# A change to a kernel

A Trainium2 kernel in Tile. Each change is traced through the code before it is run; then its result is given, and at the end why.

## The inputs

From the reference program:

~~~python
D_MODEL = 1024
BATCH = 1
SEQ = 256
DEPTH = 2
GRID_W = 64
CTX_LEN = 256
HEAD_DIM = 64
N_MIXERS = 4
GROUP_W = D_MODEL // N_MIXERS
ROPE_THETA = 10000.0
EPS = 1e-6
NEG_INF = -1e30
SWA_HEADS = GROUP_W // HEAD_DIM
SWA_KV_HEADS = SWA_HEADS // 2
SWA_WINDOW = 128
SWA_BLOCK = 128
GDN_HEADS = GROUP_W // HEAD_DIM
GDN_DK = HEAD_DIM
GDN_DV = HEAD_DIM
GDN_CONV = 5
GDN_CHUNK = 64
MLA_HEADS = GROUP_W // HEAD_DIM
MLA_Q_RANK = D_MODEL // 4
MLA_KV_RANK = D_MODEL // 8
MLA_NOPE = HEAD_DIM
MLA_ROPE = HEAD_DIM // 2
MLA_V = HEAD_DIM
MLA_BLOCK = 128
RET_HEADS = GROUP_W // HEAD_DIM
RET_DK = HEAD_DIM
RET_DV = HEAD_DIM
RET_CHUNK = 64
D_FF = 7 * D_MODEL // 2
N_EXPERTS = 8
TOP_K = 2
D_IN = sum(PROJ_SIZES)
kernel_name = 'hybrid_parallel_head_diffusion_trunk'
~~~

The reference program's inputs, by name, type and shape:

~~~text
x: float32 [1, 256, 1024]
c: float32 [1, 1024]
ctx: float32 [1, 256, 1024]
c_ctx: float32 [1024]
w_mod: float32 [2, 1024, 6144]
b_mod: float32 [2, 6144]
norm1: float32 [2, 1024]
norm2: float32 [2, 1024]
w_in: float32 [2, 1024, 2992]
w_out: float32 [2, 1024, 1024]
swa_sink: float32 [2, 4]
gdn_conv: float32 [2, 5, 768]
gdn_a_log: float32 [2, 2, 4]
gdn_dt_bias: float32 [2, 2, 4]
gdn_norm: float32 [2, 64]
mla_q_norm: float32 [2, 256]
mla_kv_norm: float32 [2, 128]
mla_w_q_up: float32 [2, 256, 384]
mla_w_kv_up: float32 [2, 128, 512]
ret_log_decay: float32 [2, 2, 4]
ret_norm: float32 [2, 256]
ffn_w_gate: float32 [1, 1024, 3584]
ffn_w_up: float32 [1, 1024, 3584]
ffn_w_down: float32 [1, 3584, 1024]
moe_router: float32 [1, 1024, 8]
moe_w_gate: float32 [1, 8, 1024, 3584]
moe_w_up: float32 [1, 8, 1024, 3584]
moe_w_down: float32 [1, 8, 3584, 1024]
final_norm: float32 [1024]
~~~

## The kernel

This version passes the check below. Parts that the changes do not touch are left out, as marked.

~~~python
from contextlib import ExitStack
import numpy as np
import concourse.bacc
import concourse.bass as bass
import concourse.bass_utils
import concourse.tile as tile
from concourse import mybir
from concourse._compat import with_exitstack
F32 = mybir.dt.float32
F32R = mybir.dt.float32r
I32 = mybir.dt.int32
AF = mybir.ActivationFunctionType
OP = mybir.AluOpType
AX = mybir.AxisListType
PSUM = bass.MemoryType.PSUM
D = 1024
KD = 8
# ... lines 18 to 25 left out
ROWN = sum(n for _, n in ROWS)
COLS = (("norm1", 8), ("norm2", 8), ("b_mod", 48), ("mla_q_norm", 2), ("mla_kv_norm", 1), ("gdn_conv", 30))
COLN = sum(n for _, n in COLS)
# ... lines 29 to 32 left out
CSTN = sum(n for _, n in CST)
CST2N = sum(n for _, n in CST2)
def shape_constants():
# ... lines 36 to 52 left out
    for nm, rot in (("h", 64), ("m", 32)):
        nf = rot // 4
        inv = np.float32(10000.0) ** (-np.arange(nf, dtype=np.float32) / np.float32(nf))
# ... lines 56 to 59 left out
        sg = np.repeat(np.array([-1.0, 1.0, -1.0, 1.0]), nf)
# ... lines 61 to 64 left out
    return np.ascontiguousarray(np.concatenate([c[n] for n, _ in CST + CST2], 1).astype(np.float32))
# ... lines 66 to 70 left out
def tile_backbone(ctx: ExitStack, tc: tile.TileContext, x, ctxs, cT, w_mod, w_in, w_out, w_q_up, w_kv_up,
                  fg, fu, fd, router, mg, mu, md, rows, cols, cst, fnorm, out, dbg=None):
# ... lines 73 to 75 left out
    cp = ctx.enter_context(tc.tile_pool(name="cp", bufs=1))
    ct = cp.tile([128, KD, 2], F32, name="ct")
    nc.sync.dma_start(ct, cT)
    cs = cp.tile([128, CSTN], F32, name="cs")
    C = {}
# ... lines 81 to 99 left out
    sp = ctx.enter_context(tc.tile_pool(name="sp", bufs=2))
    hp = ctx.enter_context(tc.tile_pool(name="hp", bufs=1))
    px = ctx.enter_context(ExitStack())
    raw = px.enter_context(tc.tile_pool(name="raw", bufs=5))
    spl = px.enter_context(tc.tile_pool(name="spl", bufs=3))
    up = px.enter_context(tc.tile_pool(name="up", bufs=1))
    pp = px.enter_context(tc.tile_pool(name="pp", bufs=1, space=PSUM))
    lp = px.enter_context(tc.tile_pool(name="lp", bufs=1))
    kp = px.enter_context(tc.tile_pool(name="kp", bufs=1))
    mp = px.enter_context(tc.tile_pool(name="mp", bufs=1))
    class Thread:
        def __init__(self, psum, sbuf):
            self.psum, self.sbuf = psum, sbuf
        def ps(self, name="acc"):
            return pp.tile([128, 512], F32, name=name, tag=self.psum[0], bufs=self.psum[1])
# ... lines 115 to 127 stand in the diff
        return ap.rearrange("p (h d) -> p h d", h=h)
    def rsq(th, src, n):
        y = small(th, n, "rsq_y")
        t = small(th, n, "rsq_t")
        V.tensor_scalar(y.bitcast(I32), src.bitcast(I32), 1, None, op0=OP.logical_shift_right)
        V.tensor_scalar(y.bitcast(I32), y.bitcast(I32), -1, 0x5F3759DF, op0=OP.mult, op1=OP.add)
        for _ in range(3):
            V.tensor_tensor(t, y, y, op=OP.mult)
            V.scalar_tensor_tensor(t, t, -0.5, src, op0=OP.mult, op1=OP.mult)
            V.scalar_tensor_tensor(y, t, 1.5, y, op0=OP.add, op1=OP.mult)
        return y
    def mm3(o_ap, lhs, rhs, start, stop, skip=False):
        lh, ll = lhs
        rh, rl = rhs
# ... lines 142 to 148 stand in the diff
            for c0, c1 in ranges:
                nc.sync.dma_start(r[:, :, w:w + c1 - c0], w2d[r0 + a * 128:r0 + a * 128 + 256, c0:c1].rearrange(
                    "(k p) c -> p k c", p=128))
                w += c1 - c0
            for j in range(2):
                hi = spl.tile([128, 512], F32R, name="hi", tag="hi")
                lo = spl.tile([128, 512], F32R, name="lo", tag="lo")
                with soon():
# ... lines 157 to 164 stand in the diff
                              w2d[a * 128:a * 128 + 512, c0:c0 + 256].rearrange("(k p) c -> p k c", p=128))
            for j in range(2):
                hi = spl.tile([128, 512], F32R, name="hi", tag="hi")
                lo = spl.tile([128, 512], F32R, name="lo", tag="lo")
                with soon():
# ... lines 170 to 187 stand in the diff
            tsplit(hi, lo, src)
            self.t.append((hi, lo))
        def get(self, k, a=slice(0, 256)):
            o = (k % 2) * 256
            return tuple(x[:, o + a.start:o + a.stop] for x in self.t[k // 2])
    def silu2(dst, src, n):
        th = ST.sh("th", n)
        S.activation(th, src, AF.Tanh, scale=0.5)
        V.scalar_tensor_tensor(dst, th, 1.0, src, op0=OP.add, op1=OP.mult)
    dp_ = ctx.enter_context(tc.tile_pool(name="dp", bufs=1, space=bass.MemoryType.DRAM))
    gated = dp_.tile([8, 128], F32, name="gated")
    def dram(t, pat, off=0):
        t = t[:, :]
        return bass.AP(tensor=t.tensor, offset=t.offset + off, ap=[list(p) for p in pat])
    H = {}
    for s in "cx":
        for t in range(2):
            H[s, t] = hp.tile([128, D], F32, name=f"h_{s}{t}")
# ... lines 206 to 208 left out
    sct = cp.tile([128, KD, 32], F32, name="sct")
    V.memset(sct, 0.0)
    th0 = cp.tile([128, KD, 2], F32, name="th0")
    S.activation(th0, ct, AF.Tanh, scale=0.5)
    V.scalar_tensor_tensor(th0, th0, 1.0, ct, op0=OP.add, op1=OP.mult)
    V.tensor_scalar(sct[:, :, 0:2], th0, 0.5, None, op0=OP.mult)
    MOD = [cp.tile([128, 48, 2], F32, name=f"mod{l}") for l in range(2)]
    def mod_part(l, n, a, p, k0, k1):
        r = raw.tile([128, 2, 512], F32, name="raw", tag="raw")
        nc.sync.dma_start(r, w_mod[l, a * 256:(a + 1) * 256, n * 512:(n + 1) * 512].rearrange(
            "(k p) c -> p k c", p=128))
        for j in range(2):
            k = a * 2 + j
            for g in range(4):
                T.matmul(p[32 * g:32 * g + 32, 0:128], sct[:, k, :], r[:, j, g * 128:(g + 1) * 128],
                         start=k == k0, stop=k == k1, skip_group_check=True)
    def mod_out(l, n, row):
        q = ps("modc")
        T.transpose(q[:, 0:128], row, ident)
        V.tensor_tensor(MOD[l][:, 4 * n:4 * n + 4, :], hv(q[:, 0:128])[:, :, 0:2],
# ... lines 229 to 235 stand in the diff
                then()
            row = short("modrow", 128)
            S.copy(row, p[:, 0:128])
# ... lines 239 to 264 stand in the diff
    def gate_rows(scratch, col, factor, p, rr, dst):
        c = small(ST, 8, "gcol")
        V.tensor_scalar(c, col, factor, None, op0=OP.mult)
        T.transpose(p[0:8, 0:128], c, ident)
        V.tensor_copy(rr, p[0:8, 0:128])
        nc.sync.dma_start(scratch[:, :], rr)
        nc.sync.dma_start(dst, dram(scratch, [[0, 128], [1, D]]))
    def gate_tile(l, kind, s, factor, apart=False):
        need_mod(l, 2 * kind + 1)
        g = (mp if apart else lp).tile([128, D], F32, name="gate", tag="kvt" if apart else "gate")
        gate_rows(gated, modcol(l, kind, s), factor, ps("gatep"), short("gate8", 128)[0:8], g)
        return g
    def add_residual(s, t, cc, p, gt):
        with soon():
            tmp = short("rtmp")
            V.tensor_tensor(tmp, p, gt[:, cc], op=OP.mult)
            V.tensor_tensor(H[s, t][:, cc], H[s, t][:, cc], tmp, op=OP.add)
    def norm_rows(s):
        ss = small(ST, 4, "ss")
        for t in range(2):
            for n in range(2):
                junk = NT.sh("junk")
                S.activation(junk, H[s, t][:, n * 512:(n + 1) * 512], AF.Square,
                             accum_out=ss[:, n * 2 + t:n * 2 + t + 1])
        ms = small(ST, 2, "ms")
        V.tensor_tensor(ms, ss[:, 0:2], ss[:, 2:4], op=OP.add)
        V.tensor_scalar(ms, ms, 1.0 / D, EPS, op0=OP.mult, op1=OP.add)
        return rsq(ST, ms, 2)
    def scale_col(l, nm, kind, s):
        scl = small(ST, 8, "scl")
        for a in (slice(0, 4), slice(4, 8)):
# ... lines 296 to 308 stand in the diff
                V.tensor_scalar(hn[:, t * 256:(t + 1) * 256], H[s, t][:, k2 * 256:(k2 + 1) * 256], r[:, t:t + 1], None,
                                op0=OP.mult)
            p = ps("utp")
            for j in range(2):
                for t in range(2):
                    T.transpose(p[:, j * 256 + t * 128:j * 256 + t * 128 + 128],
                                hn[:, t * 256 + j * 128:t * 256 + (j + 1) * 128], ident)
            for j in range(2):
                k = 2 * k2 + j
                V.tensor_scalar(p[:, j * 256:(j + 1) * 256], p[:, j * 256:(j + 1) * 256], scl[:, k:k + 1],
                                sh[:, k:k + 1], op0=OP.mult, op1=OP.add)
            U.add(p)
        return U
    def rope(src, nh, t, kind, th=None):
# ... lines 323 to 326 left out
        th = th or ST
        t1 = hv(th.sh("rope1", n), nh)
        t2 = th.sh("rope2", n)
# ... lines 330 to 337 left out
    def put_mix(s, t, k0):
        if (s, t) not in MIX:
            MIX[s, t] = lp.tile([128, D], F32, name="mix", tag=f"mix{t}")
        return MIX[s, t][:, k0 * 128:k0 * 128 + 256]
    def attend(th, tp, s, t, score_fn, nk, v_fn, scale, sink, k0):
# ... lines 343 to 346 left out
        for h in range(4):
# ... lines 348 to 351 left out
            if sink is not None:
# ... lines 353 to 355 left out
            p = th.sh("p", nk)
            S.activation(p, sc, AF.Exp, bias=nms[:, c], scale=scale, accum_out=den[:, c])
            if sink is not None:
# ... lines 359 to 363 left out
            pt = tp.ps("pt")
            for kt in range(nk // 128):
                T.transpose(pt[:, kt * 128:(kt + 1) * 128], p[:, kt * 128:(kt + 1) * 128], ident)
            pT = tp.sh("pT", nk)
            S.copy(pT, pt[:, :nk])
            po = sc
            for kt in range(nk // 128):
                T.matmul(po[:, 0:64], pT[:, kt * 128:(kt + 1) * 128], v_fn(h, kt), start=kt == 0,
                         stop=kt == nk // 128 - 1)
            V.tensor_scalar(o[:, h * 64:(h + 1) * 64], po[:, 0:64], rd[:, c], None, op0=OP.mult)
    STA = {}
    def swa_in(s, full):
        if s == "c":
            STA["kT"] = kp.tile([128, 512], F32, name="kTa", tag="kTa")
            STA["v"] = kp.tile([128, 4, 128], F32, name="va", tag="va")
        kT, v = STA["kT"], STA["v"]
        off = 0 if s == "c" else 2
        if full:
            STA["qT"] = kp.tile([128, 2, 256], F32, name="qTa", tag="qTa")
        def use(t, src):
            ka = slice((off + t) * 128, (off + t + 1) * 128)
            if not full:
                S.copy(v[:, off + t, :], src[:, 128:256])
                k = short("k", 128)
                S.copy(k, src[:, 0:128])
                p = ps("qkt")
# ... lines 390 to 393 left out
            qk = short("qk", 384)
# ... lines 395 to 403 left out
            p = ps("qkt")
# ... lines 405 to 409 left out
    def swa(th, tp, l, s):
# ... lines 411 to 413 left out
        nk = 512 if s == "x" else 256
        for t in range(2):
            def score(h, t=t):
                g, r = divmod(h, 2)
                p = th.ps("sca")
                rr = slice(g * 64, g * 64 + 64)
                T.matmul(p[:, :nk], qT[rr, r, t * 128:(t + 1) * 128], kT[rr, :nk], start=True, stop=True)
# ... lines 421 to 424 left out
                return p[:, :nk]
            attend(th, tp, s, t, score, nk, lambda h, kt: v[:, kt, (h // 2) * 64:(h // 2) * 64 + 64], 0.125, nsink, 0)
    STC = {}
    def mla_in(l, s, full, c0):
        if s == "c":
            STC["kT"] = kp.tile([96, 4, 512], F32, name="kTm", tag="kTm")
            STC["v"] = kp.tile([128, 4, 256], F32, name="vm", tag="vm")
        kT, vm = STC["kT"], STC["v"]
        if full:
            STC["qT"] = kp.tile([96, 4, 256], F32, name="qTm", tag="qTm")
# ... lines 435 to 442 left out
        def use(t, src):
            if t == 0:
                load()
            n = c0 + 160
            cp_ = ST.sh("pm", n)
            S.copy(cp_, src[:, 0:n])
            return lambda: prep(t, cp_)
        def prep(t, src):
            wkv, wq = W["kv"], W.get("q")
            cq = src[:, 0:256] if full else None
            ckv, kr = src[:, c0:c0 + 128], src[:, c0 + 128:c0 + 160]
            ms = small(AT, 2, "mlams")
            junk = AT.sh("junk", 256)
# ... lines 456 to 463 left out
            cn = AT.sh("cn")
# ... lines 465 to 467 left out
            kk = hv(AT.sh("kk", 384))
# ... lines 469 to 473 left out
            p = AT.ps("cnt")
# ... lines 475 to 478 left out
            cT_ = AT.sh("cT", 384)
# ... lines 480 to 483 left out
            pkv = AT.ps("pkv")
# ... lines 485 to 488 left out
            pk = AT.ps("pk")
# ... lines 490 to 494 left out
            pq = AT.ps("pq")
# ... lines 496 to 498 left out
            qq = hv(AT.sh("qq", 384))
# ... lines 500 to 505 left out
            pq2 = AT.ps("pq2")
# ... lines 507 to 510 left out
    def mla(th, tp, s):
        qT, kT, vm = STC["qT"], STC["kT"], STC["v"]
        nk = 512 if s == "x" else 256
        for t in range(2):
            def score(h, t=t):
                p = th.ps("scm")
                T.matmul(p[:, :nk], qT[:, h, t * 128:(t + 1) * 128], kT[:, h, :nk], start=True, stop=True)
                return p[:, :nk]
            attend(th, tp, s, t, score, nk, lambda h, kt: vm[:, kt, h * 64:(h + 1) * 64], 96.0 ** -0.5, None, 4)
    STD = {}
    def ret_tables(l):
        lg = small(ST, 8, "lg")
        S.activation(lg, R[l]["ret_log_decay"], AF.Exp)
        V.tensor_scalar(lg, lg, -1.0, None, op0=OP.mult)
        d = short("dist", 384)
        G.iota(d, pattern=[[1, 384]], base=-128, channel_multiplier=-1, allow_small_or_imprecise_dtypes=True)
        TL = mp.tile([128, 4, 384], F32, name="TL", tag="TL")
        for h in range(4):
            dp, dm = short("dp", 384), short("dm", 384)
            V.tensor_scalar(dp, d, 0.0, None, op0=OP.max)
            V.tensor_scalar(dm, d, -1.0, 0.0, op0=OP.mult, op1=OP.max)
            S.activation(dp, dp, AF.Exp, scale=lg[:, h:h + 1])
            S.activation(dm, dm, AF.Exp, scale=lg[:, 4 + h:5 + h])
            V.scalar_tensor_tensor(dp, d, 0.0, dp, op0=OP.is_ge, op1=OP.mult)
            V.scalar_tensor_tensor(dm, d, 0.0, dm, op0=OP.is_le, op1=OP.mult)
            V.tensor_tensor(TL[:, h], dp, dm, op=OP.add)
            V.tensor_scalar(TL[:, h], TL[:, h], 0.125, None, op0=OP.mult)
        dk = mp.tile([128, 2, 4, 2], F32, name="dk", tag="dk")
        dq = mp.tile([128, 2, 4, 2], F32, name="dq", tag="dq")
        lgv = lg.rearrange("p (f h) -> p h f", f=2)
        for dst, (b0, m0), (b1, m1) in ((dk, (255, -1), (0, 1)), (dq, (1, 1), (256, -1))):
            ex = small(ST, 4, "ex")
            exv = ex.rearrange("p (t f) -> p t f", t=2)
            for f, (b, m) in enumerate(((b0, m0), (b1, m1))):
                for t in range(2):
                    G.iota(exv[:, t, f:f + 1], pattern=[[0, 1]], base=b + m * 128 * t, channel_multiplier=m,
                           allow_small_or_imprecise_dtypes=True)
            for t in range(2):
                V.tensor_tensor(dst[:, t], lgv, bc(exv[:, t], 1, 4), op=OP.mult)
            S.activation(dst, dst, AF.Exp)
        V.tensor_scalar(dk, dk, 0.125, None, op0=OP.mult)
        STD.update(TL=TL, dk=dk, dq=dq)
    def ret_in(s, full):
        if full:
            STD["kT"] = mp.tile([128, 2, 256], F32, name="kTr", tag="kTr")
            STD["v"] = mp.tile([128, 2, 256], F32, name="vret", tag="vret")
        if s == "c":
            STD["pS"] = AT.ps("retS")
            STD["S"] = mp.tile([128, 2, 128], F32, name="rS", tag="rS")
        def use(t, src):
            k = short("kr", 256)
            if s == "x":
                t1, t2 = rope(hv(src[:, 0:256]), 4, t, "h")
                V.tensor_tensor(hv(k), t1, t2, op=OP.add)
            else:
                S.copy(k, src[:, 0:256])
            if full:
                S.copy(STD["v"][:, t], src[:, 256:512])
                p = ps("krt")
                for j in range(2):
                    T.transpose(p[:, j * 128:(j + 1) * 128], k[:, j * 128:(j + 1) * 128], ident)
                S.copy(STD["kT"][:, :, t * 128:(t + 1) * 128], hv(p[:, 0:256], 2))
            if s == "c":
                dv = short("dv").rearrange("p (h f d) -> p h f d", h=4, f=2)
                for f in range(2):
                    V.tensor_tensor(dv[:, :, f, :], hv(src[:, 256:512]), bc(STD["dk"][:, t, :, f], 2, 64), op=OP.mult)
                for h in range(4):
                    j, b = divmod(h, 2)
                    T.matmul(STD["pS"][b * 64:b * 64 + 64, j * 128:(j + 1) * 128], k[:, h * 64:(h + 1) * 64],
                             dv[:, h].rearrange("p f d -> p (f d)"), start=t == 0 and j == 0, stop=t == 1,
                             skip_group_check=True)
                if t == 1:
                    S.copy(STD["S"], hv(STD["pS"][:, 0:256], 2))
        return use
    def ret_qg(s):
        STD["qT"] = mp.tile([128, 2, 256], F32, name="qTr", tag="qTr")
        STD["g"] = mp.tile([128, 2, 256], F32, name="gr", tag="gr")
        def use(t, src):
            q = short("qr", 256)
# ... lines 590 to 595 left out
            p = ps("qrt")
# ... lines 597 to 600 left out
    def gate_in(dst, src, normrow):
        g = short("g", 256)
        silu2(g, src, 256)
        V.scalar_tensor_tensor(hv(dst), hv(g), 0.5, normrow, op0=OP.mult, op1=OP.mult)
    def ret(th, s):
        qT, kT, v = STD["qT"], STD["kT"], STD["v"]
        po = th.ps("reto")
        for kt in range(2):
            pp = []
            for b in range(2):
                pb = th.ps("retsc")
# ... lines 612 to 615 left out
                w = th.sh("retp")
                V.tensor_tensor(hv(w, 2), hv(pb, 2), STD["TL"][:, b::2, 128 - 128 * kt:384 - 128 * kt], op=OP.mult)
                pp.append(w)
            for t in range(2):
                for h in range(4):
                    j, b = divmod(h, 2)
                    T.matmul(po[:, t * 256 + h * 64:t * 256 + h * 64 + 64],
                             pp[b][:, j * 256 + t * 128:j * 256 + t * 128 + 128], v[:, kt, h * 64:(h + 1) * 64],
                             start=kt == 0 and t == 0 and h == 0, stop=kt == 1, skip_group_check=True)
        oc = th.sh("oc")
        ov = hv(oc, 8)
        src = po
        if s == "x":
            for t in range(2):
                d = th.sh("inter").rearrange("p (b j f d) -> p b j f d", b=2, j=2, f=2)
                for b in range(2):
                    pi = th.ps("retx")
# ... lines 633 to 648 left out
    def gn_out(th, s, oc, g, k0):
        ov = hv(oc, 8)
        sq = th.sh("sq")
# ... lines 652 to 659 left out
    def layer_rows(l):
        STD["rn"] = hv(R[l]["ret_norm"])
        STB["gn"] = bc(R[l]["gdn_norm"], 1, 4)
        ea = mp.tile([128, 16], F32, name="ea", tag="ea")
        for t in range(2):
            S.activation(hv(ea, 2)[:, :, t * 4:t * 4 + 4], hv(R[l]["gdn_a_log"], 2), AF.Exp)
        STB["ea"] = ea
    STB = {}
# ... lines 668 to 675 left out
    DIRS = (("tri_f", "neg_f", "lv_f"), ("tri_r", "neg_r", "lv_r"))
    def conv(l, sq, f, src):
        cv = CL[l]["gdn_conv"][:, f * 5:f * 5 + 5]
        y = short("y", 256)
# ... lines 680 to 685 left out
    def gdn_gate(l, s, full):
        STB["ab"] = mp.tile([128, 2, 16], F32, name="ab", tag="ab")
        if full:
            STB["g"] = mp.tile([128, 2, 256], F32, name="gg", tag="gg")
# ... lines 690 to 698 left out
    def gdn_decay(l):
# ... lines 700 to 719 left out
        g = mp.tile([128, 2, 2, 4], F32, name="gdec", tag="gdec")
# ... lines 721 to 724 left out
        be = mp.tile([128, 16], F32, name="be", tag="be")
        S.activation(be, bb, AF.Exp, scale=-1.0)
        V.tensor_scalar(be, be, 1.0, None, op0=OP.add)
        V.reciprocal(be, be)
        pr = GT[1].ps("grow")
# ... lines 730 to 732 left out
        grow = hv(GT[1].sh("grow", 256)[0:8], 2)
        V.tensor_copy(grow, hv(pr[0:8, 0:256], 2))
        DQ.dma_start(dram(rowd, [[128, 8], [1024, 2], [1, 128]]), grow)
        pc = GT[0].ps("gcum")
# ... lines 737 to 740 left out
        gc = mp.tile([128, 16], F32, name="gc", tag="gc")
        V.tensor_copy(gc, pc[:, 0:16])
        el = mp.tile([128, 16], F32, name="el", tag="el")
        V.tensor_tensor(el, pc[:, 16:32], gc, op=OP.subtract)
        S.activation(el, el, AF.Exp)
        eg = mp.tile([128, 16], F32, name="eg", tag="eg")
        S.activation(eg, gc, AF.Exp)
        neg = mp.tile([128, 16], F32, name="neg", tag="neg")
# ... lines 749 to 751 left out
        et2 = mp.tile([128, 2, 2, 2], F32, name="et2", tag="et2")
# ... lines 753 to 758 left out
        for t in range(2):
            for d in range(2):
                ET = mp.tile([128, 512], F32, name="ET", tag=f"ET{d}", bufs=2)
# ... lines 762 to 769 left out
    def gdn(l, s, full):
        sq = STB["sq"]
        kv = mp.tile([128, 2, 512], F32, name="kvt", tag="kvt")
        ss = small(GT[0], 16, "gss")
        for t in range(2):
            jk = GT[t].sh("jk")
            pk = GT[t].ps("kvp")
# ... lines 777 to 781 left out
            if full:
                pq = GT[t].ps("qp")
# ... lines 784 to 794 left out
        if full:
            rq = mp.tile([128, 8], F32, name="rq", tag="rq")
            V.tensor_scalar(rq, rr[:, 0:8], 0.125, None, op0=OP.mult)
        bp = mp.tile([128, 2, 2, 4], F32, name="bp", tag="bp")
        rk2 = small(GT[0], 8, "rk2")
        V.tensor_tensor(rk2, rk, rk, op=OP.mult)
        V.tensor_tensor(bp, STB["be"].rearrange("p (t d h) -> p t d h", t=2, d=2), bc(hv(rk2, 2), 2, 2), op=OP.mult)
        bpe = mp.tile([128, 2, 2, 4], F32, name="bpe", tag="bpe")
# ... lines 803 to 808 left out
        for t in range(2):
            ts_ = slice(t * 128, t * 128 + 128)
            for d in range(2):
                sysA[t, d] = hv(mp.tile([128, 512], F32, name="A", tag=f"A{d}", bufs=2))
            for b in range(2):
                gq = GT[t].ps("gq")
                rows_ = slice(b * 64, b * 64 + 64)
                for j in range(2):
                    T.matmul(gq[:, j * 256:j * 256 + 128], sq[rows_, 2 + j, ts_], sq[rows_, 2 + j, ts_], start=True,
                             stop=True)
                    if full:
                        T.matmul(gq[:, j * 256 + 128:j * 256 + 256], sq[rows_, 2 + j, ts_], sq[rows_, j, ts_],
                                 start=True, stop=True)
                for d in range(2):
                    ET = att[t, d]
                    for j in range(2):
                        h = 2 * j + b
                        V.scalar_tensor_tensor(sysA[t, d][:, h], ET[:, h], bp[:, t, d, h:h + 1],
                                               gq[:, j * 256:j * 256 + 128], op0=OP.mult, op1=OP.mult)
                    if full:
                        V.tensor_tensor(ET[:, b::2, :], ET[:, b::2, :], hv(gq, 2)[:, :, 128:256], op=OP.mult)
            for d in range(2):
                DQ.dma_start(mats(sysd, d * 2 + t), sysA[t, d])
        def gh(d, n):
            return mp.tile([128, 256], F32, name=n, tag=f"gh{d}", bufs=3)
# ... lines 834 to 852 left out
        def inverse(t, d, rs_):
            A, lv, q = sysA[t, d], C[DIRS[d][2]], d * 2 + t
            DT = rs_.big("DT")
            DD = rs_.big("DD")
            DT, DD = hv(DT), hv(DD)
            DQ.dma_start(DD, mats(invd, q))
            DQ.dma_start(DT, mats(invt, q))
            for li, sz in enumerate(LV):
                o_ = 0 if d == 0 else sz
                dv = DD.rearrange("p h (n w) -> p h n w", w=2 * sz)[:, :, :, o_:o_ + sz]
                p1 = rs_.ps("inv1")
                for h in range(4):
                    T.matmul(p1[:, h * 64:(h + 1) * 64], A[:, h], dv[:, h], start=True, stop=True)
                t1 = hv(rs_.half("t1"))
                V.tensor_tensor(t1, hv(p1[:, 0:256]), bc(lv[:, li * 64:(li + 1) * 64], 1, 4), op=OP.mult)
                p2 = rs_.ps("inv2")
                for h in range(4):
                    T.matmul(p2[:, h * 64:(h + 1) * 64], DT[:, h], t1[:, h], start=True, stop=True)
                V.tensor_tensor(dv, dv, p2[:, 0:256].rearrange("p (h n w) -> p h n w", h=4, w=sz), op=OP.subtract)
                pt = rs_.ps("dtr")
                for h in range(4):
                    T.transpose(pt[:, h * 128:(h + 1) * 128], DD[:, h], ident)
                S.copy(DT.rearrange("p h c -> p (h c)"), pt)
            r0, r1 = (slice(0, 64), slice(64, 128))[::1 if d == 0 else -1]
            p1 = rs_.ps("top1")
            for h in range(4):
                T.matmul(p1[r1, h * 64:(h + 1) * 64], A[r0, h, r1], DD[r0, h, r0], start=True, stop=True,
# ... lines 880 to 882 left out
            p2 = rs_.ps("top2")
            for h in range(4):
                T.matmul(p2[r0, h * 64:(h + 1) * 64], t1[r1, h], DT[r1, h, r1], start=True, stop=True,
                         skip_group_check=True)
            S.copy(DT[r0, :, r1], hv(p2[r0, 0:256]))
            return DT
        oacc = mp.tile([128, 2, 256], F32, name="oacc", tag="oacc") if full else None
        touched = set()
        def scan(step, d, DT, at, rs_):
            t = step if d == 0 else 1 - step
            ts_ = slice(t * 128, t * 128 + 128)
            st = STB.get(("s", d)) if not (s == "c" and step == 0) else None
            if st is not None:
                rv = hv(rs_.half("rv"))
                qs = hv(rs_.half("qs")) if full else None
                kq = rs_.ps("kq")
                for j in range(2):
                    T.matmul(kq[:, j * 128:j * 128 + 128], sq[:, 2 + j, ts_], st[:, j], start=True, stop=True)
                    if full:
                        T.matmul(kq[:, 256 + j * 128:384 + j * 128], sq[:, j, ts_], st[:, j], start=True, stop=True)
# ... lines 903 to 909 left out
            py = rs_.ps("py")
            for h in range(4):
                T.matmul(py[:, h * 64:(h + 1) * 64], DT[:, h], rv[:, h], start=True, stop=True)
# ... lines 913 to 918 left out
            if not (s == "x" and step == 1):
                pd = rs_.ps("pd")
# ... lines 921 to 926 left out
                for b in range(2):
                    q = slice(b * 64, b * 64 + 64)
                    if st is None:
                        V.tensor_copy(ns[q, :, q], hv(pd[q, 0:128], 2))
                        continue
                    for j in range(2):
                        V.scalar_tensor_tensor(ns[q, j, q], st[q, j, q], et2[q, t, d, j:j + 1],
                                               pd[q, j * 64:(j + 1) * 64], op0=OP.mult, op1=OP.add)
                STB["s", d] = ns
            if full:
                po = rs_.ps("go")
                for h in range(4):
                    T.matmul(po[:, h * 64:(h + 1) * 64], at[:, h], vk[:, h], start=True, stop=True)
                oa = hv(oacc[:, t])
                if st is not None:
# ... lines 942 to 949 left out
        class Res:
            pass
        def res(d):
            r_ = Res()
            r_.ps = GT[d].ps
            r_.big = lambda n: mp.tile([128, 512], F32, name=n, tag=f"{n}{d}")
            r_.half = lambda n: gh(d, n)
            return r_
        for step in range(2):
            for d in range(2):
                t = step if d == 0 else 1 - step
                rs_ = res(d)
                DT = inverse(t, d, rs_)
                scan(step, d, DT, att[t, d], rs_)
        if full:
            of = oacc.rearrange("p t c -> p (t c)")
            V.tensor_tensor(hv(of, 8), hv(of, 8), bc(rq, 2, 64), op=OP.mult)
# ... lines 967 to 982 stand in the diff
                if nxt:
                    later.append(nxt)
            for f in later:
                f()
            later.clear()
# ... lines 988 to 999 stand in the diff
        def gdn_groups():
            tok([(1280, 1552)], gdn_gate(l, s, True))
            feat(2, 4)
            feat(0, 2)
            yield
        def ret_groups():
            tok([(2224, 2736)], ret_in(s, True))
            tok([(1968, 2224), (2736, 2992)], ret_qg(s))
            yield
        def att_groups():
            tok([(1552, 1968)], mla_in(l, s, True, 256))
            yield
            tok([(0, 512)], swa_in(s, True))
            yield
# ... lines 1014 to 1021 stand in the diff
        def groups():
            for g in order:
# ... lines 1024 to 1030 stand in the diff
            for j in range(2):
                for t in range(2):
                    T.transpose(p[:, j * 256 + t * 128:j * 256 + t * 128 + 128],
                                MIX[s, t][:, (2 * k2 + j) * 128:(2 * k2 + j + 1) * 128], ident)
# ... lines 1035 to 1045 stand in the diff
        with soon():
# ... lines 1047 to 1080 stand in the diff
    def tapT(name, s):
        if name in dbg:
            for t in range(2):
                nc.sync.dma_start(dbg[name][t * 128:(t + 1) * 128], H[s, t])
    def tapM(name, s):
        if name in dbg:
            for t in range(2):
                nc.sync.dma_start(dbg[name][t * 128:(t + 1) * 128], MIX[s, t])
    def first_loads():
        nc.sync.dma_start(cs, cst[:, 0:CSTN])
        nc.sync.dma_start(cl, cols)
        load_stream("c")
        STN["c"] = norm_rows("c")
    nc.sync.dma_start(rw, bass.AP(tensor=rows.tensor, offset=rows.offset, ap=[[0, 128], [ROWN, 2], [1, ROWN]]))
    layer_rows(0)
    ret_tables(0)
    mod(0, [0, 2, 1, 3], first_loads)
    zero = short("zero")
    V.memset(zero, 0.0)
    for t in (invd, invt):
        for w in range(4):
            nc.sync.dma_start(t[:, w * 512:(w + 1) * 512], zero)
        nc.sync.dma_start(t[:, 2048:2064], zero[:, 0:16])
    STATE = [[mp.tile([128, 2, 128], F32, name=f"st{d}{i}", tag=f"st{d}{i}") for i in range(2)] for d in range(2)]
# ... lines 1105 to 1113 stand in the diff
    ret(AT, "c")
    mla(AT, AT, "c")
    swa(AT, AT, 0, "c")
    tapM("m_c0", "c")
    load_stream("x")
    g = proj(0, "x", "rga")
    for _ in range(3):
        next(g)
    outproj(0, "c")
    for _ in g:
        pass
    gdn(0, "x", True)
    ret(AT, "x")
    mla(AT, AT, "x")
# ... lines 1128 to 1149 stand in the diff
    g = proj(1, "x", "gra")
    next(g)
    with soon():
        gdn(1, "x", True)
    next(g)
    ret(AT, "x")
# ... lines 1156 to 1164 stand in the diff
    px.close()
    ep = ctx.enter_context(tc.tile_pool(name="ep", bufs=1, reuse_waits="tile"))
    er = ctx.enter_context(tc.tile_pool(name="er", bufs=8, side="right", reuse_waits="tile"))
    er2 = ctx.enter_context(tc.tile_pool(name="er2", bufs=2, side="right", reuse_waits="tile"))
    es_ = ctx.enter_context(tc.tile_pool(name="es", bufs=7, reuse_waits="tile"))
    ew = ctx.enter_context(tc.tile_pool(name="ew", bufs=6, reuse_waits="tile"))
    eg = ctx.enter_context(tc.tile_pool(name="eg", bufs=2, reuse_waits="tile"))
    pgu = ctx.enter_context(tc.tile_pool(name="pgu", bufs=4, space=PSUM, reuse_waits="tile"))
    pdn = ctx.enter_context(tc.tile_pool(name="pdn", bufs=2, space=PSUM, reuse_waits="tile"))
    ptr = ctx.enter_context(tc.tile_pool(name="ptr", bufs=2, space=PSUM, reuse_waits="tile"))
    def pt_(name):
        return ptr.tile([128, 512], F32, name=name, tag="tr")
    def pg_(name):
        return pgu.tile([128, 512], F32, name=name, tag="gu")
    def sh_(name):
        return ew.tile([128, 512], F32, name=name, tag="w")
    def norm_rows2():
        ss = small(ST, 4, "ss")
# ... lines 1183 to 1186 left out
        ms = small(ST, 2, "ms")
        V.tensor_tensor(ms, ss[:, 0:2], ss[:, 2:4], op=OP.add)
        V.tensor_scalar(ms, ms, 1.0 / D, EPS, op0=OP.mult, op1=OP.add)
        return rsq(ST, ms, 2)
# ... lines 1191 to 1197 left out
    hn = [ep.tile([128, D], F32, name=f"hn{t}", tag=f"hn{t}") for t in range(2)]
# ... lines 1199 to 1203 left out
    rt = ep.tile([128, KD, NE], F32, name="rt", tag="rt")
    nc.sync.dma_start(rt, router.rearrange("(k p) e -> p k e", p=128))
    plg = pg_("plg")
    for k2 in range(4):
# ... lines 1208 to 1217 left out
        for j in range(2):
            k = 2 * k2 + j
            for t in range(2):
                T.matmul(plg[:, t * 8:t * 8 + 8], u[:, j * 256 + t * 128:j * 256 + t * 128 + 128], rt[:, k, :],
                         start=k == 0 and t == 0, stop=k == KD - 1, skip_group_check=True)
# ... lines 1223 to 1272 left out
    fa = [ep.tile([128, D], F32, name=f"fa{t}", tag=f"fa{t}") for t in range(2)]
    nslab = [0]
    def wsl(w2d, r0, c0):
# ... lines 1276 to 1279 left out
        q.dma_start(rr_, w2d[r0:r0 + 512, c0:c0 + 512].rearrange("(k p) c -> p k c", p=128))
# ... lines 1281 to 1286 left out
    def gather(e, rnd):
        oh = sh_("oh")
        for t in range(2):
            o_ = oh[:, t * 128:(t + 1) * 128]
            if rnd:
                rk_ = small(ST, 1, "rk_")
# ... lines 1293 to 1296 left out
        hi = eg.tile([128, KD, 128], F32R, name="xhi", tag="xhi")
        lo = eg.tile([128, KD, 128], F32R, name="xlo", tag="xlo")
# ... lines 1299 to 1318 left out
    def part(xs, w, e, f):
        hi, lo = xs[:2]
        p = pg_("gu")
        for a in range(2):
            for j, wh, wl in wsl(w[e], a * 512, f * 512):
                k = a * 4 + j
                mm3(p, (hi[:, k], lo[:, k]), (wh, wl), k == 0, k == KD - 1)
        return p
    def hidden(pg, pu):
        th = sh_("eth")
        with soon():
            S.activation(th, pg, AF.Tanh, scale=0.5)
            V.scalar_tensor_tensor(th, th, 1.0, pg, op0=OP.add, op1=OP.mult)
            V.tensor_tensor(th, th, pu, op=OP.mult)
        return th
    def turn(th):
        with soon():
# ... lines 1336 to 1343 left out
    def down(pdo, h2, e, f):
        hh, hl = h2
        for n in range(2):
            for j, wh, wl in wsl(md[e], f * 512, n * 512):
                mm3(pdo[n], (hh[:, j], hl[:, j]), (wh, wl), f == 0 and j == 0, f == NF - 1 and j == 3)
    def scatter(pdo, ohT, e, first):
        y = eg.tile([128, D], F32, name="y", tag="y")
# ... lines 1351 to 1361 left out
    def experts(rnd):
        prev, nxt, acc = None, gather(0, rnd), None
        for e in range(NE):
            xs = nxt
            for f in range(NF):
                pg = part(xs, mg, e, f)
                h2 = turn(prev[0]) if prev else None
                pu = part(xs, mu, e, f)
                th = hidden(pg, pu)
                if f == NF - 2 and e + 1 < NE:
                    nxt = gather(e + 1, rnd)
                if prev:
                    acc = finish(prev, h2, acc, rnd)
                prev = (th, e, f, xs[2])
        finish(prev, turn(prev[0]), acc, rnd)
    def finish(prev, h2, acc, rnd):
        _, e, f, ohT = prev
        if f == 0:
            acc = [pdn.tile([128, 512], F32, name="pd", tag="pd") for _ in range(2)]
        down(acc, h2, e, f)
        if f == NF - 1:
            scatter(acc, ohT, e, rnd == 0 and e == 0)
        return acc
    gt = ep.tile([128, D], F32, name="g2t", tag="g2t")
    gate_rows(gated, modcol(1, 5, "x"), 1.0, pt_("gatep"), sh_("gate8")[0:8, 0:128], gt)
# ... lines 1387 to 1390 left out
    for t in range(2):
        V.tensor_tensor(fa[t], fa[t], gt, op=OP.mult)
        V.tensor_tensor(H["x", t], H["x", t], fa[t], op=OP.add)
    fn = eg.tile([128, D], F32, name="fn", tag="y")
    nc.sync.dma_start(fn, bass.AP(tensor=fnorm.tensor, offset=fnorm.offset, ap=[[0, 128], [1, D]]))
# ... lines 1396 to 1399 left out
def layout(**inp):
# ... lines 1401 to 1409 left out
    for k, n in (("fg", "ffn_w_gate"), ("fu", "ffn_w_up"), ("fd", "ffn_w_down"), ("router", "moe_router"),
# ... lines 1411 to 1423 left out
def kernel(**inputs):
# ... lines 1425 to 1428 left out
    o = nc.dram_tensor("out_0_dram", (256, D), F32, kind="ExternalOutput").ap()
# ... lines 1430 to 1433 left out
    return np.asarray(r.results[0]["out_0_dram"]).reshape(1, 256, D)
~~~

## The check

Each version is built for the chip and then run in the instruction-level simulator with its race detector on. The run must end, and the outputs must be finite and agree with the reference within bounds. A version can fail by a data race, a semaphore race, a deadlock, NaN or inf, wrong values, a read of memory that it has not written, or a refusal by the build. The simulator fills memory that was never written with NaN and refuses most reads of bytes that still belong to an earlier tile. Tile gives a tile its slot at its first write; tiles of one tag take their slots in the order in which the code first writes them, while other ready work may be reordered; a deadlock over slots is found when the kernel is built.

## Change 1, to the kernel above

~~~diff
--- before.py
+++ after.py
@@ -115,13 +115,24 @@
         def sh(self, name, n=512, dtype=F32):
             pool = mp if self in GT else lp
             return pool.tile([128, 512], dtype, name=name, tag=self.sbuf[0], bufs=self.sbuf[1])[:, :n]
-    ST = Thread(("acc", 4), ("sw", 7))
+    class Long(Thread):
+        run, alone = 0, True
+        def acc(self, n=2):
+            return [pp.tile([128, 512], F32, name="acc", tag=f"a{self.run}", bufs=2) for _ in range(n)]
+        def done(self):
+            self.run ^= 1
+        def ps(self, name):
+            b = 1 - self.run
+            if self.alone:
+                self.done()
+            return pp.tile([128, 512], F32, name=name, tag=f"a{b}", bufs=2)
+    ST = Long(None, ("sw", 7))
     AT = Thread(("am", 2), ("aw", 4))
-    NT = Thread(("acc", 4), ("nw", 2))
+    NT = Thread(None, ("nw", 2))
     GT = [Thread((f"g{d}", 1), (f"gw{d}", 1)) for d in range(2)]
     def small(th, n, name):
         return sp.tile([128, n], F32, name=name, tag=f"{th.sbuf[0]}s{n}", bufs=6 if n == 32 else 10 if n < 16 else 14)
-    short, ps, pa = ST.sh, ST.ps, ST.ps
+    short, ps = ST.sh, ST.ps
     def soon():
         return tc.high_priority(offset=6000)
     def hv(ap, h=4):
@@ -142,7 +153,7 @@
         T.matmul(o_ap, lh, rh, start=start, stop=False, skip_group_check=skip)
         T.matmul(o_ap, lh, rl, start=False, stop=False, skip_group_check=skip)
         T.matmul(o_ap, ll, rh, start=False, stop=stop, skip_group_check=skip)
-    def slabs(w2d, nk, ranges, r0=0):
+    def slabs(w2d, nk, ranges, r0=0, ticks=()):
         for a in range(0, nk, 2):
             r = raw.tile([128, 2, 512], F32, name="raw", tag="raw")
             w = 0
@@ -157,8 +168,9 @@
                     S.copy(hi[:, :w], r[:, j, :w])
                     V.tensor_tensor(lo[:, :w], r[:, j, :w], hi[:, :w].bitcast(F32), op=OP.subtract)
                 yield a + j, hi[:, :w], lo[:, :w]
-            tick()
-    def halfslabs(w2d, nk, c0):
+            if a // 2 in ticks:
+                tick()
+    def halfslabs(w2d, nk, c0, ticks=()):
         for a in range(0, nk, 4):
             r = raw.tile([128, 2, 512], F32, name="raw", tag="raw")
             nc.sync.dma_start(r.rearrange("p a (b c) -> p (a b) c", c=256),
@@ -170,18 +182,21 @@
                     tsplit(hi, lo, r[:, j])
                 for i in range(2):
                     yield a + j * 2 + i, hi[:, i * 256:i * 256 + 256], lo[:, i * 256:i * 256 + 256]
-            tick()
+            if a // 4 in ticks:
+                tick()
     def tsplit(dst_hi, dst_lo, src):
         S.copy(dst_hi, src)
         V.tensor_tensor(dst_lo, src, dst_hi.bitcast(F32), op=OP.subtract)
     class Parts:
-        def __init__(self, apart=False):
-            self.t, self.apart = [], apart
+        def __init__(self, tags=None):
+            self.t, self.tags = [], tags
         def tile(self, n):
             i = len(self.t)
-            if self.apart:
-                return mp.tile([128, 512], F32R, name=f"u{n}", tag=f"A{i % 2}" if n == "h" else f"D{'DT'[i // 2]}{i % 2}",
-                               bufs=2 if n == "h" else 1)
+            if self.tags:
+                tag = self.tags[2 * i + (n == "l")]
+                return (kp if tag in ("qTa", "qTm") else mp).tile(
+                    [128, 1024 if tag == "qTm" else 512], F32R, name=f"u{n}", tag=tag,
+                    bufs=2 if tag in ("A0", "A1") else 1)[:, 0:512]
             return up.tile([128, 512], F32R, name=f"u{n}", tag=f"u{n}{i}")
         def add(self, src):
             hi, lo = self.tile("h"), self.tile("l")
@@ -229,7 +244,7 @@
                         bc(CL[l]["b_mod"][:, 4 * n:4 * n + 4], 2, 2), op=OP.add)
     def mod(l, chunks, then):
         for n in chunks:
-            p = pa("modp")
+            p = ps("modp")
             for a in range(4):
                 mod_part(l, n, a, p, 0, KD - 1)
             if n == chunks[0]:
@@ -239,26 +254,28 @@
             mod_out(l, n, row)
     mrow = cp.tile([128, 128], F32, name="mrow")
     def mod_step(l, n, a):
-        p = pa("modp")
+        p = ps("modp")
         mod_part(l, n, a, p, 2 * a, 2 * a + 1)
         if a == 0:
             V.tensor_copy(mrow, p[:, 0:128])
         else:
             V.tensor_tensor(mrow, mrow, p[:, 0:128], op=OP.add)
-        if a == 3:
-            mod_out(l, n, mrow)
     class Fill:
-        steps, every, n = [], 1, 0
-    def put_fill(l, chunks, every):
+        steps, out = [], None
+    def put_fill(l, chunks):
         Fill.steps += [(l, n, a) for n in chunks for a in range(4)]
-        Fill.every, Fill.n = every, 0
     def tick():
-        Fill.n += 1
-        if Fill.steps and Fill.n % Fill.every == 0:
-            mod_step(*Fill.steps.pop(0))
+        if Fill.out:
+            mod_out(*Fill.out, mrow)
+            Fill.out = None
+        if Fill.steps:
+            l, n, a = Fill.steps.pop(0)
+            mod_step(l, n, a)
+            if a == 3:
+                Fill.out = l, n
     def need_mod(l, n):
-        while any(st[0] == l and st[1] <= n for st in Fill.steps):
-            mod_step(*Fill.steps.pop(0))
+        while Fill.out or any(st[0] == l and st[1] <= n for st in Fill.steps):
+            tick()
     SI = {"x": 0, "c": 1}
     def modcol(l, kind, s):
         return MOD[l][:, kind * 8:kind * 8 + 8, SI[s]]
@@ -296,13 +313,13 @@
             V.scalar_tensor_tensor(scl[:, a], modcol(l, kind, s)[:, a], 1.0, CL[l][nm][:, a], op0=OP.add, op1=OP.mult)
         return scl
     STN = {}
-    def ut(l, which, s):
+    def ut(l, which, s, tags=None):
         nm, ksh, ksc = (("norm1", 0, 1), ("norm2", 3, 4))[which]
         need_mod(l, 2 * ksc + 1)
         r = STN.pop(s) if s in STN else norm_rows(s)
         scl = scale_col(l, nm, ksc, s)
         sh = modcol(l, ksh, s)
-        U = Parts()
+        U = Parts(tags)
         for k2 in range(4):
             hn = NT.sh("hn")
             for t in range(2):
@@ -967,16 +984,18 @@
             gn_out(GT[0], s, of, STB["g"], 2)
     def proj(l, s, order):
         with soon():
-            U = ut(l, 0, s)
+            U = ut(l, 0, s, None if order else ("oacc", "gg", "qTr", "gr", "kTr", "vret", "qTa", "qTm"))
         w = w_in[l]
         later = []
+        ticks = range(4) if l == 0 else ()
         def tok(ranges, use):
             width = sum(b - a for a, b in ranges)
-            p2 = [pa() for _ in range(2)]
-            for k, wh, wl in slabs(w, KD, ranges):
+            p2 = ST.acc()
+            for k, wh, wl in slabs(w, KD, ranges, ticks=ticks):
                 for t in range(2):
                     a = slice(t * 128, t * 128 + 128)
                     mm3(p2[t][:, :width], U.get(k, a), (wh, wl), k == 0, k == KD - 1)
+            ST.done()
             for t in range(2):
                 with soon():
                     nxt = use(t, p2[t])
@@ -988,12 +1007,13 @@
         def feat(f0, nf):
             if f0 == 2:
                 STB["sq"] = mp.tile([128, 6, 256], F32, name="sqkv", tag="sqkv")
-            b = [pa() for _ in range((nf + 1) // 2)]
-            for k, wh, wl in slabs(w, KD, [(512 + f0 * 128, 512 + (f0 + nf) * 128)]):
+            b = ST.acc((nf + 1) // 2)
+            for k, wh, wl in slabs(w, KD, [(512 + f0 * 128, 512 + (f0 + nf) * 128)], ticks=ticks):
                 for f in range(nf):
                     a = slice(f * 128, f * 128 + 128)
                     mm3(b[f // 2][:, (f % 2) * 256:(f % 2) * 256 + 256], (wh[:, a], wl[:, a]),
                         U.get(k), k == 0 and f % 2 == 0, k == KD - 1, skip=True)
+            ST.done()
             for f in range(nf):
                 with soon():
                     conv(l, STB["sq"], f0 + f, b[f // 2][:, (f % 2) * 256:(f % 2) * 256 + 256])
@@ -1014,8 +1034,8 @@
         def short_groups():
             tok([(1536, 1552)], gdn_gate(l, s, False))
             feat(2, 4)
+            tok([(2224, 2736)], ret_in(s, False))
             yield
-            tok([(2224, 2736)], ret_in(s, False))
             tok([(1808, 1968)], mla_in(l, s, False, 0))
             tok([(256, 512)], swa_in(s, False))
             yield
@@ -1024,7 +1044,7 @@
                 yield from {"g": gdn_groups, "r": ret_groups, "a": att_groups}[g]()
         return groups() if order else short_groups()
     def outproj(l, s, gt=None):
-        U = Parts(gt is None)
+        U = Parts(("A0", "A0", "A1", "A1", "DT0", "DT1", "DD0", "DD1") if gt is None else None)
         gt = gt or gate_tile(l, 2, s, 1.0, True)
         for k2 in range(4):
             p = ps("mixt")
@@ -1035,11 +1055,12 @@
             U.add(p)
         del MIX[s, 0], MIX[s, 1]
         for n in range(2):
-            p2 = [pa() for _ in range(2)]
+            p2 = ST.acc()
             for k, wh, wl in slabs(w_out[l], KD, [(n * 512, n * 512 + 512)]):
                 for t in range(2):
                     a = slice(t * 128, t * 128 + 128)
                     mm3(p2[t], U.get(k, a), (wh, wl), k == 0, k == KD - 1)
+            ST.done()
             for t in range(2):
                 add_residual(s, t, slice(n * 512, n * 512 + 512), p2[t], gt)
     def ffn(l, s):
@@ -1047,34 +1068,38 @@
             gt = gate_tile(l, 5, s, 0.5)
             U = ut(l, 1, s)
         for gq in range(FF // 512):
-            pg = [pa() for _ in range(2)]
-            for k, wh, wl in slabs(fg, KD, [(gq * 512, gq * 512 + 512)]):
+            pg = ST.acc()
+            for k, wh, wl in slabs(fg, KD, [(gq * 512, gq * 512 + 512)], ticks=(1,)):
                 for f in range(4):
                     a = slice(f * 128, f * 128 + 128)
                     mm3(pg[f // 2][:, (f % 2) * 256:(f % 2) * 256 + 256], (wh[:, a], wl[:, a]),
                         U.get(k), k == 0 and f % 2 == 0, k == KD - 1, skip=True)
+            ST.done()
             hh, hl = [], []
             for i in range(2):
                 with soon():
                     t1 = short("fs")
                     silu2(t1, pg[i], 512)
-                pu = pa()
-                for k, wh, wl in halfslabs(fu, KD, gq * 512 + i * 256):
+                pu, = ST.acc(1)
+                for k, wh, wl in halfslabs(fu, KD, gq * 512 + i * 256, ticks=(0,)):
                     for f in range(2):
                         a = slice(f * 128, f * 128 + 128)
                         mm3(pu[:, f * 256:f * 256 + 256], (wh[:, a], wl[:, a]), U.get(k), k == 0 and f == 0,
                             k == KD - 1, skip=True)
+                if i:
+                    ST.done()
                 with soon():
                     V.tensor_tensor(t1, t1, pu, op=OP.mult)
                     hh.append(ST.sh("hh", 512, F32R))
                     hl.append(ST.sh("hl", 512, F32R))
                     tsplit(hh[i], hl[i], t1)
             for n in range(2):
-                p2 = [pa() for _ in range(2)]
-                for k, wh, wl in slabs(fd, 4, [(n * 512, n * 512 + 512)], r0=gq * 512):
+                p2 = ST.acc()
+                for k, wh, wl in slabs(fd, 4, [(n * 512, n * 512 + 512)], r0=gq * 512, ticks=(0,) * n):
                     for t in range(2):
                         a = slice((k % 2) * 256 + t * 128, (k % 2) * 256 + t * 128 + 128)
                         mm3(p2[t], (hh[k // 2][:, a], hl[k // 2][:, a]), (wh, wl), k == 0, k == 3)
+                ST.done()
                 for t in range(2):
                     add_residual(s, t, slice(n * 512, n * 512 + 512), p2[t], gt)
             yield
@@ -1105,9 +1130,10 @@
     for d in range(2):
         for i in range(2):
             V.memset(STATE[d][i], 0.0)
+    ST.alone = False
     g = proj(0, "c", "gra")
     next(g)
-    put_fill(0, range(4, 12), 1)
+    put_fill(0, range(4, 12))
     for _ in g:
         pass
     gdn(0, "c", True)
@@ -1128,22 +1154,26 @@
     swa(AT, AT, 0, "x")
     tapM("m_x0", "x")
     need_mod(0, 11)
-    put_fill(1, range(12), 3)
+    put_fill(1, range(12))
     g = ffn(0, "c")
     for _ in range(5):
         next(g)
     outproj(0, "x")
+    layer_rows(1)
+    ret_tables(1)
     for _ in g:
         pass
     tapT("h_c0", "c")
-    with soon():
-        layer_rows(1)
-        ret_tables(1)
-    for _ in ffn(0, "x"):
+    g = ffn(0, "x")
+    for _ in range(2):
+        next(g)
+    c1 = proj(1, "c", "")
+    next(c1)
+    gdn(1, "c", False)
+    for _ in g:
         pass
-    for _ in proj(1, "c", ""):
+    for _ in c1:
         pass
-    gdn(1, "c", False)
     tapT("h_x0", "x")
     if "stop0" in dbg:
         return
@@ -1156,9 +1186,11 @@
     gt = gate_tile(1, 2, "x", 1.0)
     for _ in g:
         pass
+    ST.alone = True
     swa(ST, AT, 1, "x")
     mla(ST, AT, "x")
     tapM("m_x1", "x")
+    ST.alone = False
     outproj(1, "x", gt)
     tapT("h_x1", "x")
     need_mod(1, 11)
~~~

### Trace

1. The diff, hunk by hunk.
- `Long`: `ST` leaves tag `acc` (bufs 4) for tags `a0`, `a1` (bufs 2 each); `acc` uses `a{run}`, `ps` uses `a{1-run}`; `NT` loses its PSUM tag; `pa` is removed.
- `slabs`, `halfslabs`: `tick()` only at listed indices.
- `Parts`: `tags` list of eight; `qTm` tile is `[128, 1024]` sliced to 512.
- `mod`, `mod_step`: `ps`; `mod_out` is deferred to the next `tick` through `Fill.out`.
- `need_mod`: loops on `tick`.
- `ut`, `proj`: with `order == ""`, U lives in `oacc, gg, qTr, gr, kTr, vret, qTa, qTm`.
- `tok`, `feat`, `outproj`, `ffn`: `ST.acc()` and `ST.done()`.
- `short_groups`: `ret_in` moves before the first `yield`.
- Driver: `ST.alone` toggles; `layer_rows(1)`, `ret_tables(1)` move earlier; the first group of `proj(1,"c")` and `gdn(1,"c")` run inside `ffn(0,"x")`.

2. PSUM space. a0 2 + a1 2 + am 2 + g0 + g1 = 8 banks. The Trainium skill, "PSUM — Partial Sum Buffer", gives 8 banks per partition, so the total fits exactly. No printed line calls `NT.ps`; only `NT.sh` appears.

3. SBUF space. `oacc, gg, qTr, gr, kTr, vret, qTa` are 512 four-byte elements per partition, 2048 B, equal to the new tiles. `qTm` was `[96, 4, 256]`, 4096 B; the new `[128, 1024]` is 4096 B. No tag grows. In `outproj`, A0 and A1 (bufs 2) take two tiles each, and DT0, DT1, DD0, DD1 take one each.

4. `mod(0, [0,2,1,3])` with `alone` true and run 0. Chunk 0: `modp` takes a1, run 1. `then()` holds `norm_rows`, no PSUM in the printed lines. `modc` takes a0, run 0. Every later chunk repeats a1 then a0. Each tile is read before the second next tile of its tag is written.

5. `tok` in layer 0, `alone` false, run r. `p2` holds both slots of a{r}. The four ticks call `ps`, giving a{1-r}: `modp` is read at once into `mrow`, `modc` is read in `mod_out`. After `done`, run is 1-r and `ps` inside `use` gives a{r}. Can `use(0)` ask for a slot that it itself holds? In `ret_in`, `use(0)` reads p2[0] (rope or `S.copy(k, ...)`, `S.copy(STD["v"]...)`), then `krt` needs a slot of a{r}, and for "c" the `dv` products read p2[0] after that. The readers of p2[0] need only `sw` tiles and `mp` tiles, none of which wait on `krt`, so p2[0] releases. `use(1)` likewise frees p2[1]. The printed `rope` takes only `sh` tiles. The middle of `swa_in` and `ret_qg` is left out; their printed parts show one `ps` in each branch of `swa_in` and one in `ret_qg`.

6. Deferred `mod_out`. `tick` emits `mod_out` (reads `mrow` by `T.transpose`) before the next `mod_step` with `a == 0` overwrites `mrow`; Tile orders that write after the read. Is `MOD` read before it is written? `ut` and `gate_tile` call `need_mod`, which loops while `Fill.out` is set. For `need_mod(l, n)`: the last step with chunk ≤ n has `a == 3`, sets `Fill.out`, and the loop runs one more `tick`, which writes the chunk. That tick may start the next chunk with `a == 0`; `mrow` then holds a partial sum that the next tick continues. `mrow` has no other printed user.

7. Tick counts. `ffn` has 4 ticks per gq (fg 1, fu 2, fd `(0,)*1` 1). Layer 1 has 48 steps. `ffn(0,"c")` 7 gq gives 28, two gq of `ffn(0,"x")` give 8: 36 steps, chunks 0 to 8. `ut(1,0,"c")` needs chunks ≤ 3, already out. `gate_tile(1,2)` needs ≤ 5; the last five groups of `ffn(0,"x")` end the list, before `need_mod(1, 11)`.

8. One gq of `ffn`, run r. `pg` on a{r}; tick on a{1-r}; `done`. `silu2` reads pg[0]. `pu0` on a{1-r}; its tick takes a{r}, the slot of pg[0], whose readers are already written and independent. `pu1` on a{1-r}, second slot; tick on a{r} after pg[1] is read. `done` gives r. fd n=0 on a{r}, no tick, `done`; n=1 on a{1-r}, tick on a{r} after the residual adds of n=0, `done`. Run is r again at `yield`, with no PSUM tile held. `sw` use per gq: fs, th, hh, hl twice, then rtmp; `hh`/`hl` hold 4 of 7 slots and are dead after the gq.

9. Interleave of `c1` with `ffn(0,"x")`. The ffn U sits in `up` tags `uh0..ul3` for all 7 gq; `c1` U avoids them through `tags`. `proj` is not a generator itself: `ut` runs at the call, after `H["c"]` is final from `ffn(0,"c")`. Are the eight tags free? Their earlier tiles belong to layer 0 "x" (`gdn`, `ret`, `swa`, `mla`), all written before. Are they requested again while U lives, up to `swa_in(c, False)`? With `full` false: `gdn_gate` skips `gg`, `ret_in` skips `kTr`/`vret`, `gdn` skips `oacc`, `mla_in` skips `qTm`, `swa_in` skips `qTa`, `ret_qg` is not called. The next requests come in `proj(1,"x")` and, for `oacc`, in `gdn(1,"x")`, after the last reader of U.

10. `gdn(1,"c",False)` now precedes `mla_in`, `swa_in` of "c". It needs `ab`, `sq` and the decay tables, from `gdn_gate` and `feat(2,4)` in the first group. It takes `kvt`, last held by the gate of `outproj(0,"x")`, and A, DT, DD, last held by that outproj's U; all their readers are written earlier. The call site of `gdn_decay` is left out.

11. `layer_rows(1)`, `ret_tables(1)` now follow `outproj(0,"x")`. Readers of layer-0 `rn`, `gn`, `TL`, `dk`, `dq`, `ea` are `ret_in`, `ret_qg`, `ret`, `gdn_gate` and `gdn_decay` of layer 0, written before. `ret_tables` uses `sw` between gq 4 and 5: `d` lives across eight dp/dm tiles with bufs 7, and each pair dies after its add, so a free slot exists beside `d`. `dk` is ready for `ret_in(c)` in `c1`. `retS` on `am` is read at `t == 1` inside that group.

12. `swa(ST, AT, 1, "x")` with `alone` true. Each score tile alternates tag: h0 a{1-r}, h1 a{r}, h2, h3. `po = sc` reuses the score bank with `start=kt == 0`; `pt` is on `am`. Each tile dies at its `tensor_scalar`. `outproj(1,"x")` then uses `ps("mixt")` and `acc` on opposite tags.

13. Accumulation flags are unchanged; each tile owns a bank, so a tick's `first_mm` on the other tag clears no bits of the open group. In `mod_part` each quadrant group starts at `k == k0`.

14. Weighing. No printed line shows a fault. The riskiest access is the U of `proj(1,"c","")` living in eight borrowed tags across five ffn groups and `gdn`; the `if full:` guards close it. Next is the two-slot `ps` inside `use` after `ST.done()`, closed where `src` is copied before the transpose. A slot deadlock in left-out lines is the remaining risk. The forecast is a pass.

Verdict before the run: it passes the check (chance of passing: 66 in 100).

### Result

The version passed the check.

## Why change 1 passed

A near version deadlocked:

~~~text
DeadlockException: Deadlock detected!
Tile ul_9796 (needed by I-9798, InstTensorTensor from kernel.py::189) is waiting for a slot of tag 'qTa' of pool 'kp' (bufs=1); all of that tag's slots are held by uh_9795.
Tile hi_9999 (needed by I-10001, InstTensorCopy from kernel.py::168) is waiting for a slot of tag 'hi' (without tag= or offset=, a tile's tag is its name) of pool 'spl' (bufs=3); all of that tag's slots are held by hi_9870, hi_9880, hi_9983.
Tile acc_9980 (needed by I-9993, InstMatmult from kernel.py::153) is waiting for a slot of tag 'a1' of pool 'pp' (bufs=2); all of that tag's slots are held by acc_9979, utp_9788.
[cut]
~~~

From that version to this one:

~~~diff
--- before.py
+++ after.py
@@ -195,6 +195,7 @@
             if self.tags:
                 tag = self.tags[2 * i + (n == "l")]
-                return (kp if tag == "qTa" else mp).tile([128, 512], F32R, name=f"u{n}", tag=tag,
-                                                         bufs=2 if tag in ("A0", "A1") else 1)
+                return (kp if tag in ("qTa", "qTm") else mp).tile(
+                    [128, 1024 if tag == "qTm" else 512], F32R, name=f"u{n}", tag=tag,
+                    bufs=2 if tag in ("A0", "A1") else 1)[:, 0:512]
             return up.tile([128, 512], F32R, name=f"u{n}", tag=f"u{n}{i}")
         def add(self, src):
@@ -984,5 +985,5 @@
     def proj(l, s, order):
         with soon():
-            U = ut(l, 0, s, None if order else ("oacc", "gg", "qTr", "gr", "kTr", "vret", "qTa", "qTa"))
+            U = ut(l, 0, s, None if order else ("oacc", "gg", "qTr", "gr", "kTr", "vret", "qTa", "qTm"))
         w = w_in[l]
         later = []
~~~

The weakest place is the borrowed-tag list in `proj`. `Parts.tile` picks `self.tags[2 * i + (n == "l")]`, and `ut` calls `U.add(p)` four times, so it makes eight tiles. All eight must be live together, because every `tok` and `feat` reads `U.get(k, ...)` for k = 0 to 7, up to `swa_in(s, False)`. The rule, from the code and confirmed by the message: a tag with `bufs=1` holds one live tile, so each of the eight needs its own tag.

The near version listed `"qTa", "qTa"`. Entries 6 and 7 are the hi and lo of the fourth pair. `tsplit` writes hi, then computes `dst_lo` from `dst_hi.bitcast(F32)`. That subtract needs a slot of `qTa` for `ul_9796`, and the only slot is held by `uh_9795`, which the subtract itself reads. The message names this pair at I-9798. The waits on `hi` and `a1` are likely downstream: `utp_9788` is likely the `src` of that subtract. Tile found the cycle while building, so no program existed.

This version ends the list with `"qTm"`, routes it to `kp`, and sizes it `[128, 1024]`, 4096 B per partition, equal to `[96, 4, 256]`. The `if full:` guards keep `qTa` and `qTm` from being requested while U lives.

The trace in hindsight. Step 9 decided it: eight tags, none requested again while U lives; step 3 matched `qTm` at 4096 B. Neither said outright that the eight must be distinct, which is what the near version broke.

Step 7 is one short at "36 steps". With 7 groups, the first five of `ffn(0, "c")` give 20 steps, and the last of them has `a == 3` and sets `Fill.out`. The `gate_tile` call in `outproj(0, "x")` then runs `need_mod`, which adds one tick. That makes 37 steps before `proj(1, "c", "")`, with chunks 0 to 8 written and chunk 9 begun. The step's conclusion stands.

Steps 5, 9 and 10 rested on left-out lines (`swa_in`, `ret_qg`, `gdn_gate`, the `gdn_decay` call). Step 7 took 7 groups from `D_FF` / 512, with `FF` not printed. The pass settles step 14's doubt about a slot deadlock in those lines; a chip run is not run.

To carry over. When tiles that must be live together are moved onto borrowed pool tags, count per tag the tiles live at once against its `bufs`, and check that no other code requests those tags before the last reader. A hi/lo pair of separate tiles, where the instruction that first writes lo reads hi, can never share a one-slot tag.
